# A change to a kernel

A Trainium2 kernel in raw Bass. Each change is traced through the code before it is run; then its result is given, and at the end why.

## The inputs

From the reference program:

~~~python
D_MODEL = 1024
BATCH = 1
SEQ = 512
DEPTH = 1
CHUNK = 64
Q_BLOCK = 128
SB_HEADS = 8
SB_HEAD_DIM = 64
SB_WIDTH = SB_HEADS * SB_HEAD_DIM
GLA_HEADS = 4
GLA_KEY_WIDTH = D_MODEL // 2
GLA_VALUE_WIDTH = D_MODEL
GLA_DK = GLA_KEY_WIDTH // GLA_HEADS
GLA_DV = GLA_VALUE_WIDTH // GLA_HEADS
GLA_GATE_RANK = 16
GLA_GATE_TAU = 16.0
D_FF = 4 * D_MODEL
EPS = 1e-6
SPLIT_SIZES = (SB_WIDTH, SB_WIDTH, SB_WIDTH,
               GLA_KEY_WIDTH, GLA_KEY_WIDTH, GLA_VALUE_WIDTH, GLA_VALUE_WIDTH, GLA_GATE_RANK,
               D_MODEL, D_MODEL)
D_IN = 3 * SB_WIDTH + 2 * GLA_KEY_WIDTH + 2 * GLA_VALUE_WIDTH + GLA_GATE_RANK + 2 * D_MODEL
DEPTH_2 = 2
N_MIXERS = 2
HEAD_DIM = 64
V_DIM = 2 * HEAD_DIM
N_HEADS = D_MODEL // V_DIM
QK_WIDTH = N_HEADS * 2 * HEAD_DIM
V_WIDTH = N_HEADS * V_DIM
ROT_DIM = HEAD_DIM // 4
ROPE_THETA = 500000.0
CONV_WIDTH = 3
CONV_DIM = D_MODEL
D_FF_2 = 4 * D_MODEL
N_ATTN = (DEPTH_2 + 1) // 2
N_CONV = DEPTH_2 // 2
def setup_inputs(seed=0):
    out = dict(first_inputs(seed))
    for name, value in second_inputs(seed + 1).items():
        if name != "x":
            out[name + "_2"] = value
    return out
def setup_inputs(seed=0):
    import zlib
    import numpy as np
    out = dict(_drawn_inputs(seed))
    spreads = {}
    factors = {'norm_mix': 2.86,
     'b_gate_up': 3.639,
     'gla_norm': 21.0,
     'norm_mlp': 25.29,
     'attn_lambda_q2_2': 8.0,
     'attn_lambda_k2_2': 7.622,
     'attn_subln_g_2': 11.337,
     'norm_mlp_pre_2': 2.909,
     'norm_mlp_post_2': 3.159,
     'attn_lambda_q1_2': 64.0,
     'attn_lambda_k1_2': 8.0,
     'norm_mixer_post_2': 2.866}
    for name, (base, spread) in spreads.items():
        noise = np.random.default_rng([zlib.crc32(name.encode()), seed]).standard_normal(out[name].shape)
        drawn = base * np.exp(spread * noise) if base else spread * noise
        out[name] = __import__('jax').numpy.asarray(drawn.astype(out[name].dtype))
    for name, factor in factors.items():
        out[name] = (out[name] * factor).astype(out[name].dtype)
    return out
~~~

## The kernel

This version passes the check below. Parts that the changes do not touch are left out, as marked.

~~~python
from contextlib import ExitStack
import numpy as np
import concourse.bass as bass
from concourse import mybir
F32 = mybir.dt.float32
F32R = mybir.dt.float32r
BF16 = mybir.dt.bfloat16
U8 = mybir.dt.uint8
ALU = mybir.AluOpType
ACT = mybir.ActivationFunctionType
AX = mybir.AxisListType
P = 128
SEQ = 512
D = 1024
TT = SEQ // P
KT = D // P
# ... lines 17 to 21 left out
GLA_HEADS, GLA_DK, GLA_DV, GLA_RANK, GLA_TAU = 4, 128, 256, 16, 16.0
# ... lines 23 to 25 left out
N_GAINS = 2 + 1 + GLA_HEADS + 3 * KT
# ... lines 27 to 32 left out
C_GQ, C_GK, C_GV, C_GOUT, C_LOW = 1536, 2048, 2560, 3584, 4608
# ... lines 34 to 63 left out
def shape_constants():
# ... lines 65 to 75 left out
    for base in (0, DIFF_DIM):
        for part, sign in ((0, -1.0), (half, 1.0)):
            cos[base + part:base + part + half] = np.cos(ang)
            sin[base + part:base + part + half] = sign * np.sin(ang)
# ... lines 80 to 87 left out
def build(nc, w, out):
    ph, n_quads, n_blocks = plan()
    ctx = ExitStack()
    with ctx:
# ... lines 92 to 96 left out
        def sem(name):
            sems[name] = ctx.enter_context(nc.semaphore(name))
            return sems[name]
        x_r = twin("x_r", [P, TT * D], F32R)
        x_tm = sb("x_tm", [P, TT, D])
        a_hi = sb("a_hi", [P, KT, SEQ], F32R)
        a_lo = sb("a_lo", [P, KT, SEQ], F32R)
        h_hi_f = twin("h_hi_f", [P, KT * SEQ], F32)
        h_hi = sb("h_hi", [P, KT, SEQ], F32R)
        h_lo_f = twin("h_lo_f", [P, KT * SEQ], F32)
        h_lo = sb("h_lo", [P, KT, SEQ], F32R)
# ... lines 108 to 110 left out
        y_r = twin("y_r", [P, TT * D], F32R)
# ... lines 112 to 121 left out
        causal_b = sb("causal_b", [P, P], BF16)
        strict_b = sb("strict_b", [P, P], BF16)
        gains = sb("gains", [P, N_GAINS + 1])
        b_gate = gains[:, 3:7]
        convw = gains[:, 7:31].rearrange("p (a b) -> p a b", a=3)
        small = sb("small", [P, 256])
        stat = sb("stat", [P, 7, DIFF_HEADS * TT])
        ps = ctx.enter_context(nc.psum_tensor("ps", [P, 8, 512], F32))
        psf = ps[:].rearrange("p b n -> p (b n)")
        xf = x_tm[:].rearrange("p a b -> p (a b)")
        yf = y_tm[:].rearrange("p a b -> p (a b)")
        hhf = h_hi[:].rearrange("p a b -> p (a b)")
        hlf = h_lo[:].rearrange("p a b -> p (a b)")
        qkf = qk[:].rearrange("p a b -> p (a b)")
        y_fm = yf.rearrange("p (a b) -> p a b", a=KT)
        ident = consts[:, K_ID:K_ID + P]
# ... lines 138 to 146 stand in the diff
        gain_rows = tmp[:, P:2 * P]
        tmp4 = tmp.rearrange("p (a b) -> p a b", a=4)
        junk = qkf[:, 0:1024]
        g_add, g_turn = qkf[:, 7168:8192], qkf[:, 6144:7168]
        y_gained = qkf[:, 1024:1024 + TT * D].rearrange("p (a b) -> p a b", a=TT)
        sb_own = [t % 2 == 1 or t == 0 for t in range(SB_HEADS)]
        sb_sp = [h_hi_f[:, 2048:4096] if own else yf[:, 2048:4096] for own in sb_own]
        sb_lo = [hhf[:, 2048:4096] if own else y_r[:, 2048:4096] for own in sb_own]
        sb_t, sb_w, sb_wlo = ([z_[:, 0:TRI] for z_ in v] for v in (sb_sp, sb_sp, sb_lo))
        sb_hi = hhf[:, 0:2048]
        sb_whi = sb_hi[:, 0:TRI]
        sbv_hi = arena_r[:, 0:2048].rearrange("p (a b) -> p a b", a=TT)
        sbv_lo = arena_r[:, 2048:4096].rearrange("p (a b) -> p a b", a=TT)
        o_sb = tmp4
        o_hi, o_lo = sbv_hi, sbv_lo
        g_q, g_k = h_lo_f[:, 0:2048], h_lo_f[:, 2048:4096]
        g_f = [qkf[:, 4096:6144], qkf[:, 6144:8192], h_hi_f[:, 0:2048], h_hi_f[:, 2048:4096]]
        g_at = yf[:, 2048:4096]
        g_kt = h_hi_f[:, 0:1536]
        g_state = [h_hi_f[:, 2048:3072], h_hi_f[:, 3072:4096], yf[:, 0:1024]]
        g_o = [h_lo_f[:, 2048:3072], h_lo_f[:, 3072:4096], yf[:, 1024:2048], yf[:, 2048:3072]]
        silu = arena[:, 0:4096].rearrange("p (a b) -> p a b", a=TT)
        ahf = a_hi[:].rearrange("p a b -> p (a b)")
        alf = a_lo[:].rearrange("p a b -> p (a b)")
# ... lines 171 to 173 left out
        pair_hi = [z_.rearrange("p (a b) -> p a b", a=4) for z_ in (y_r[:, 0:2048], hhf[:, 0:2048])]
        pair_raw = [z_.rearrange("p (a b) -> p a b", a=4) for z_ in (yf[:, 2048:4096], h_hi_f[:, 2048:4096])]
        pair_lo = [z_.rearrange("p (a b) -> p a b", a=4) for z_ in (y_r[:, 2048:4096], hhf[:, 2048:4096])]
        pair_v = [[hlf[:, 2048 * u + 1024 * z_:2048 * u + 1024 * (z_ + 1)].rearrange("p (i n) -> p i n", i=TT) for z_ in range(2)]
                  for u in range(2)]
        o_tm = [qkf[:, SEQ * t:SEQ * (t + 1)] for t in range(DIFF_HEADS)]
        ot_hi = [arena_r[:, 2560:3072], arena_r[:, 3584:4096]] + [a_hi[:, t] for t in range(2, DIFF_HEADS)]
        ot_lo = [arena_r[:, 3072:3584], qkrf[:, 7680:8192]] + [a_lo[:, t] for t in range(2, DIFF_HEADS)]
# ... lines 182 to 199 left out
        low_in = sem("low_in")
# ... lines 201 to 204 left out
        up_in = sem("up_in")
# ... lines 206 to 234 left out
        low_split, low_mm, low_out, up_mm = sem("low_split"), sem("low_mm"), sem("low_out"), sem("up_mm")
# ... lines 236 to 257 left out
        turn_base, n = {}, 0
        for name, k in turns.items():
            turn_base[name] = n
            n += k
        turn_banks = {"h": 0, "o_gla": ph["proj_sb"].b % 2, "h_mlp0": ph["mlp0"].b % 2,
                      "h_mix1": ph["qkv"].b % 2, "h_mlp1": ph["mlp1"].b % 2,
                      "h_conv": ph["conv_in"].b % 2, "h_mlp2": ph["mlp2"].b % 2}
        G_GLA, G_SUBLN = 0, 2
        GAIN_LOADS = 4
        SB_Z, SIDE = 2048, 7
        DIFF_S = [{3: 1024 + 512 * c, 2: 2048 + 512 * c, 0: 2432 + 512 * c, 1: 3072 + 256 * c} for c in range(2)]
        DIFF_TURN, DIFF_OUT = 1024, 7
        first_pair, first_part = ph["qkv"].q, ph["w_o_first"].q
        bank_done, bank_free, u_out, u_read, silu_done = sem("bank_done"), sem("bank_free"), sem("u_out"), sem("u_read"), sem("silu_done")
        go_out = sem("go_out")
        clamped = sem("clamped")
        last_tap = sem("last_tap")
# ... lines 275 to 280 stand in the diff
            def __call__(self, ins):
                self.n += 1
                ins.then_inc(self.sm, 1)
                self.eng.wait_ge(self.sm, self.n)
        def slot_fill(p, blk, qi):
            if p.quads == 1:
                return (p.q + blk + 2) // 2 + 1
            assert p.q % 2 == 0
            return p.q // 2 + blk + 2
        def tok_block(dst, blk):
            return dst[:, :, bass.ds(blk * NBLK, NBLK)]
        def fm_tiles(dst, blk, c):
            return dst.rearrange("p (a b) -> p a b", a=8)[:, 4 * blk + 2 * c:4 * blk + 2 * c + 2]
        def fm_block(dst, blk):
            return dst.rearrange("p (a b) -> p a b", a=8)[:, 4 * blk:4 * blk + 4]
        def clear_y(eng, n):
            nc.vector.memset(yf, 0.0).then_inc(y_clear, 1)
            eng.wait_ge(y_clear, n)
        woven = [(name, blk) for name in WOVEN for blk in range(ph[name].blocks)]
        woven_quads = [(g, qi) for g, (name, blk) in enumerate(woven) for qi in range(ph[name].quads)]
# ... lines 301 to 332 left out
        def pairs(eng, p, blocks=None, peel=0):
# ... lines 334 to 337 left out
            left = blocks - peel
            if left == 2:
                yield peel
            elif left > 2:
# ... lines 342 to 345 left out
        def _(sp):
# ... lines 347 to 373 left out
            w_in = w["w_in"][0]
            p = ph["sb_qk"]
            for half in range(2):
                for i in (2 * half, 2 * half + 1):
                    sp.dma_start(x_tm[:, i], w["x"][0, P * i:P * (i + 1), :]).then_inc(x_in[i], 16)
                load_quad(p, 0, 0, half, cols(w_in, C_SBQ))
            load(p, 1, 1, cols(w_in, C_SBQ))
            stream("sb_v", cols(w_in, C_SBV))
            stream("g_qk", cols(w_in, C_GQ))
            stream("g_v", cols(w_in, C_GV))
            stream("gate_sb", cols(w_in, C_GATE_SB))
            stream("proj_sb", cols(w["w_proj_sb"][0]))
            stream("g_out", cols(w_in, C_GOUT))
            stream("gate_gla", cols(w_in, C_GATE_GLA))
# ... lines 388 to 393 left out
            for p in range(PAIRS):
                for z_ in range(3):
                    n = first_pair + 3 * p + z_
                    cs = slice(D * z_ + PAIR_COLS * p, D * z_ + PAIR_COLS * (p + 1))
                    load_one(n, w_raw[:, n % 2].rearrange("p a n -> p (a n)").rearrange("p (k n) -> p k n", k=KT),
# ... lines 399 to 417 left out
        def _(pool):
            dma = pool.dma_start
            pstep = Steps(pool, pool_step)
            def gain_row(dst, name, row=None):
                src = w[name] if row is None else w[name][row]
                dma(dst, src.rearrange("(a n) -> a n", a=1).partition_broadcast(P)).then_inc(grow_in, 16)
# ... lines 424 to 430 left out
                for pair in ((0, 1), (2, 3)):
                    for n in (add, turn_):
                        for i in pair:
                            if n is not None:
                                refine(name, n, i)
            pstep(nc.gpsimd.memset(halves, -0.5))
            rows = [(w["gla_norm"][0].rearrange("(k p) -> k p", p=P), 2), (w["attn_subln_g_2"], 1),
                    (w["b_gate_up"][0].rearrange("(k p) -> k p", p=P), GLA_HEADS),
                    (w["conv_w_2"][0].rearrange("c (k p) -> (c k) p", p=P), 3 * KT)]
            r = 0
            for src, n in rows:
                dma(gain_rows[r:r + n], src).then_inc(gains_in, 16)
                r += n
            assert r == N_GAINS
            refine_tiles("h")
            dma(consts[:, K_ID + P:K_STRICT + P], w["shape_consts"][:, K_ID + P:K_STRICT + P]).then_inc(consts_in, 16)
# ... lines 447 to 455 stand in the diff
                nc.gpsimd.tensor_tensor(sp[:, AFTER[0] + P:AFTER[0] + 2 * P], sp[:, COL[1] + P:COL[1] + 2 * P],
                                        sp[:, COL[2]:COL[2] + P], ALU.add)
                for j in range(3):
                    last = nc.gpsimd.tensor_copy(sp[:, AFTER[j]:AFTER[j] + P], sp[:, COL[j + 1]:COL[j + 1] + P])
                last.then_inc(sp_after, 1)
            def level_diff(n):
                h = 1 << n
                pool.wait_ge(sb_pv, 6 if n == 0 else SB_HEADS)
                if n == 1:
                    pool.wait_ge(osb_lo, TT)
                if n >= 4:
                    pool.wait_ge(g_mm, n - 2)
                b2 = b_cum.rearrange("p (m two n) -> p m two n", two=2, n=h)
                f2 = g_f[n % 4].rearrange("p (m two n) -> p m two n", two=2, n=h)
                mid = b2[:, :, 0, h - 1:h].to_broadcast([P, 2048 // (2 * h), h])
                nc.gpsimd.tensor_tensor(f2[:, :, 1], b2[:, :, 1], mid, ALU.subtract)
                nc.gpsimd.tensor_tensor(f2[:, :, 0], mid, b2[:, :, 0], ALU.subtract).then_inc(g_diff, 1)
# ... lines 473 to 487 left out
            dma(x_tm[:], w["x"][0].rearrange("(i p) n -> p i n", p=P)).then_inc(x_again, 16)
# ... lines 489 to 496 left out
            dma(tmp[:, 0:2 * SEQ], w["shape_consts"][:, K_COS:K_MASKS]).then_inc(tables_in, 16)
            for n, name in enumerate(("q1", "k1", "q2", "k2")):
                dma(lam_in[:, n], w[f"attn_lambda_{name}_2"].partition_broadcast(P)).then_inc(tables_in, 16)
            half = ROT // 2
            pool.wait_ge(rot_clear, 2)
            for p in range(PAIRS):
                for z_ in range(2):
                    pool.wait_ge(raw_out, 4 * p + 2 * z_ + 2)
                    if p:
                        pool.wait_ge(rope_done, 2 * p + z_ - 1)
                    r2 = rot[z_].rearrange("p (a b) -> p a b", a=2)
                    for base in (0, DIFF_DIM):
                        for a, b in ((0, half), (half, 0)):
                            dma(r2[base + a:base + a + half],
                                pair_raw[p % 2][base + b:base + b + half, 2 * z_:2 * z_ + 2]).then_inc(swapped[z_], 16)
# ... lines 512 to 528 left out
        def _(pe):
            mm = nc.tensor.matmul
# ... lines 531 to 553 left out
            def ordered_block(p, blk, u, hi, lo, name):
# ... lines 555 to 558 left out
                def tile(j, qi, part=range(QUAD)):
                    s = slot_of(p, u, qi)
                    js = slice(P * j, P * (j + 1))
                    for a in part:
                        k = QUAD * qi + a
                        for x, (left, right) in enumerate(((hi[:, k, js], w_hi[:, s, a]), (hi[:, k, js], w_lo[:, s, a]),
                                                           (lo[:, k, js], w_hi[:, s, a]))):
                            last = mm(ps[:, bank0 + j], left, right, start=(k == 0 and x == 0), stop=(k == KT - 1 and x == 2))
# ... lines 567 to 582 left out
            def multiply(hi, lo, s, qi, bank0, quads, token_major, halves=False):
                for a in range(QUAD):
                    k = QUAD * qi + a
                    for j in range(4):
# ... lines 587 to 591 left out
                        for x, (left, right) in enumerate(parts):
                            last = mm(ps[:, bank0 + j], left, right, start=(k == 0 and x == 0),
                                      stop=(k == QUAD * quads - 1 and x == 2), skip_group_check=halves)
                return last
            def multiply_ordered(hi, lo, s, bank0):
                for j in range(TT):
                    js = slice(P * j, P * (j + 1))
                    for a in range(QUAD):
                        k = QUAD + a
                        for x, (left, right) in enumerate(((hi[:, k, js], w_hi[:, s, a]), (hi[:, k, js], w_lo[:, s, a]),
                                                           (lo[:, k, js], w_hi[:, s, a]))):
                            last = mm(ps[:, bank0 + j], left, right, start=False, stop=(a == QUAD - 1 and x == 2))
# ... lines 604 to 606 left out
            def multiply_half(hi, lo, s, bank0, half, ks=range(QUAD), qi=0):
                ts_ = slice(SEQ // 2 * half, SEQ // 2 * (half + 1))
                for a in ks:
                    k = QUAD * qi + a
                    for j in range(4):
                        js = slice(P * j, P * (j + 1))
                        for x, (left, right) in enumerate(((w_hi, hi), (w_hi, lo), (w_lo, hi))):
                            last = mm(ps[:, bank0 + j, ts_], left[:, s, a, js], right[:, k, ts_],
                                      start=(half == 0 and k == 0 and x == 0), stop=False, skip_group_check=True)
                return last
            def half_pass(s, qi, bank0, half, x, js=range(4)):
                left, right = ((w_hi, a_hi), (w_hi, a_lo), (w_lo, a_hi))[x]
                ts_ = slice(SEQ // 2 * half, SEQ // 2 * (half + 1))
                for j in js:
                    for a in range(QUAD):
                        last = mm(ps[:, bank0 + j, ts_], left[:, s, a, P * j:P * (j + 1)], right[:, QUAD * qi + a, ts_],
# ... lines 623 to 639 left out
            def begin_h():
# ... lines 641 to 659 left out
                multiply(a_hi, a_lo, s1, 1, bank0, 2, False, True).then_inc(quad_done, 1)
# ... lines 661 to 690 left out
            A, H = (a_hi, a_lo), (h_hi, h_lo)
# ... lines 692 to 718 left out
            for _ in range(10):
                mm(ps[:, 0, 0:P], ident, ident, start=True, stop=True, skip_group_check=True)
# ... lines 721 to 723 left out
            for qi in range(2):
# ... lines 725 to 727 left out
                multiply(hi=a_hi, lo=a_lo, s=slot_of(p, 0, qi), qi=qi, bank0=4 * (p.b % 2), quads=2,
                         token_major=True).then_inc(quad_done, 1)
                if qi == 0:
                    pe.wait_ge(banks_free, p.b)
                    pe.wait_ge(gains_in, GAIN_LOADS * 16)
                    nc.tensor.transpose(ps[:, SIDE, 0:N_GAINS], gain_rows[0:N_GAINS],
                                        ident[0:N_GAINS, 0:N_GAINS]).then_inc(gains_turned, 1)
            def woven_piece(m, j):
# ... lines 736 to 748 left out
                for a in range(QUAD):
# ... lines 750 to 756 left out
                    for x, (left, right) in enumerate(parts):
                        last = mm(ps[:, j], left, right, start=(k == 0 and x == 0), stop=(k == QUAD * quads - 1 and x == 2))
# ... lines 759 to 770 left out
            def sb_scores(t):
# ... lines 772 to 775 left out
                for j in (0, 1, 3, 2):
                    out_ = z[:, COL[j]:COL[j] + SEQ - P * j]
                    js = slice(P * j, P * (j + 1))
                    for x, (k_, q_) in enumerate(((kh, qh), (kh, ql), (kl, qh))):
                        mm(out_, k_[:, js], q_[:, P * j:], start=(x == 0 and j != 3), stop=True, skip_group_check=True)
                for j in range(TT):
                    last = mm(z[:, COL[j]:COL[j] + P], ident_b[:], strict_b[:], start=False, stop=True, skip_group_check=True)
                last.then_inc(z_ready, 1)
            def sb_sums(t):
                pe.wait_ge(sp_lo, t + 1)
                for part in (sb_hi, sb_lo[t]):
                    for c, n in ((0, 512), (512, 512), (1024, 256)):
                        mm(z[:, c:c + n], ntri[:], part[:, c:c + n], start=False, stop=True, skip_group_check=True)
                    for j in range(3):
                        n, c = SEQ - P * (j + 1), COL[j] + P
                        last = mm(z[:, c:c + n], nones[:], part[:, AFTER[j]:AFTER[j] + n], start=False, stop=True,
                                  skip_group_check=True)
                last.then_inc(c_ready, 1)
            def sb_values(t):
                pe.wait_ge(sbw_lo, t + 1)
                if t:
                    pe.wait_ge(osb_out, t)
                else:
                    pe.wait_ge(u_out, GLA_HEADS)
                vs = slice(P * (t // 2), P * (t // 2 + 1))
                for j in range(TT):
                    ws = slice(COL[j], COL[j] + SEQ - P * j)
                    for x, (v_, w_) in enumerate(((sbv_hi, sb_whi), (sbv_hi, sb_wlo[t]), (sbv_lo, sb_whi))):
                        last = mm(ps[:, SIDE, P * j:], v_[:, j, vs], w_[:, ws], start=(j == 0 and x == 0), stop=True,
                                  skip_group_check=True)
# ... lines 806 to 823 stand in the diff
            for h in range(GLA_HEADS):
                feed(1)
                gate_up(h)
            for t in range(SB_HEADS):
                if t:
                    feed(4)
                sb_sums(t)
                feed(1)
                if t < SB_HEADS - 1:
                    sb_scores(t + 1)
                feed(1)
                sb_values(t)
            def level(n):
                if n:
                    pe.wait_ge(g_fac, n)
                    pe.wait_ge(g_sel, n)
                else:
                    pe.wait_ge(w_exp, SB_HEADS)
                    pe.wait_ge(osb_out, SB_HEADS)
                left, right = (g_k, g_q) if n == 0 else (g_f[(n - 1) % 4], g_f[(n - 1) % 4])
                for m in range(16):
                    ms = slice(P * m, P * (m + 1))
                    last = mm(psf[:, 2048 + P * m:2048 + P * (m + 1)], left[:, ms], right[:, ms], start=True, stop=True)
                last.then_inc(g_mm, 1)
            def state_parts(c, col):
                for h in range(GLA_HEADS):
                    m = 3 * h + c
                    last = mm(psf[:, col + GLA_DV * h:col + GLA_DV * (h + 1)], g_kt[:, P * m:P * (m + 1)],
                              x_tm[:, c, GLA_DV * h:GLA_DV * (h + 1)], start=True, stop=True)
                return last
            def gla_out(c):
# ... lines 855 to 857 left out
                for h in range(GLA_HEADS):
                    dst = ps[:, 6 - 2 * (c % 2) + h // 2, GLA_DV * (h % 2):GLA_DV * (h % 2 + 1)]
                    col = SEQ * h + P * c
                    last = mm(dst, g_at[:, col:col + P], x_tm[:, c, GLA_DV * h:GLA_DV * (h + 1)], start=True, stop=(c == 0))
                    if c:
                        last = mm(dst, g_q[:, col:col + P], g_state[c - 1][:, GLA_DV * h:GLA_DV * (h + 1)], start=False, stop=True)
# ... lines 864 to 920 left out
            multiply(a_hi, a_lo, slot_of(p, 0, 1), 1, bank0, 2, False, True).then_inc(quad_done, 1)
# ... lines 922 to 925 left out
            pair_w = [[z_[:, u].rearrange("p a n -> p (a n)").rearrange("p (k n) -> p k n", k=KT) for z_ in (w_hi, w_lo)]
                      for u in range(2)]
            def pair_pass(z_, half, x, fs=range(2)):
                ts_ = slice(SEQ // 2 * half, SEQ // 2 * (half + 1))
                wh, wl = pair_w[(first_pair + z_) % 2]
                left, right = ((wh, a_hi), (wh, a_lo), (wl, a_hi))[x]
                for f in fs:
                    for k in range(KT):
                        last = mm(ps[:, 2 * z_ + f, ts_], left[:, k, P * f:P * (f + 1)], right[:, k, ts_],
# ... lines 935 to 956 left out
            for z_ in range(2):
                for f in range(2):
                    for x in range(1 - z_, 3):
                        last = pair_pass(z_, 1, x, (f,))
                    last.then_inc(quad_done if f else pair_bank, 1)
            def pair_piece(m, c):
                p, z_ = m // 3, m % 3
# ... lines 964 to 968 left out
                if c % 2 == 0:
                    if z_:
                        pe.wait_ge(raw_out, 4 * p + 2 * (z_ - 1) + bank + 1)
                    else:
                        pe.wait_ge(v_lo, 2 * (p - 1) + bank + 1)
                if z_ < 2:
                    fs = slice(P * bank, P * (bank + 1))
                    for k in range(4 * (c % 2), 4 * (c % 2) + 4):
                        for x, (left, right) in enumerate(((wh, a_hi), (wh, a_lo), (wl, a_hi))):
                            last = mm(ps[:, bank], left[:, k, fs], right[:, k], start=(k == 0 and x == 0), stop=(k == KT - 1 and x == 2))
                else:
                    js = slice(P * c, P * (c + 1))
                    out_ = ps[:, bank, PAIR_COLS * (c % 2):PAIR_COLS * (c % 2 + 1)]
                    for k in range(KT):
                        for x, (left, right) in enumerate(((a_hi, wh), (a_hi, wl), (a_lo, wh))):
                            last = mm(out_, left[:, k, js], right[:, k], start=(c % 2 == 0 and k == 0 and x == 0), stop=True,
# ... lines 985 to 992 left out
            def part(blk, j, ks):
                s = (first_part + blk) % 2
                js = slice(P * j, P * (j + 1))
                for k in ks:
                    for x, (left, right) in enumerate(((ot_hi[k], w_hi), (ot_hi[k], w_lo), (ot_lo[k], w_hi))):
                        last = mm(ps[:, j % 2], left[:, js], right[:, s, k], start=(k == 0 and x == 0), stop=(k == QUAD - 1 and x == 2))
                return last
            def part_piece(blk, j):
# ... lines 1001 to 1008 left out
                part(blk, j, range(QUAD)).then_inc(quad_done if j == TT - 1 else part_bank, 1)
            def diff_scores(t):
# ... lines 1011 to 1018 left out
                for steps in (((3, 3), (2, 1)), ((1, 2), (0, 0))):
                    for i0, i1 in steps:
                        for x, (zq, zk) in enumerate(((pair_hi, pair_hi), (pair_hi, pair_lo), (pair_lo, pair_hi))):
                            for c, i in enumerate((i0, i1)):
# ... lines 1023 to 1025 left out
                                mm(psf[:, DIFF_S[c][i]:DIFF_S[c][i] + n], zq[u][rows, f, P * i:P * (i + 1)], zk[u][rows, 2 + f, 0:n],
                                   start=starts, stop=True, skip_group_check=True)
                    for both in steps:
                        for c, i in enumerate(both):
                            col = DIFF_S[c][i] + P * i
                            last = mm(psf[:, col:col + P], ident_b[:], causal_b[:], start=False, stop=True, skip_group_check=True)
# ... lines 1032 to 1041 left out
            def diff_values(t):
# ... lines 1043 to 1048 left out
                for j in range(TT):
                    ws = slice(COL[j], COL[j] + SEQ - P * j)
                    for x, (left, right) in enumerate(((vh, pt_f), (vl, pt_f), (vh, pt_l))):
                        last = mm(ps[:, DIFF_OUT, P * j:], left[:, j, vs], right[:, ws], start=(j == 0 and x == 0), stop=True,
# ... lines 1053 to 1081 left out
            for j in range(2):
                part(0, j, range(0, 2))
            diff_scores(6)
            diff_back(5)
            for j in range(2):
                part(0, j, range(2, QUAD)).then_inc(part_bank, 1)
# ... lines 1088 to 1101 left out
            def rest(blk, j, ks):
                s = slot_of(p, blk, 0)
                js = slice(P * j, P * (j + 1))
                for k in ks:
                    for x, (left, right) in enumerate(((ot_hi[k], w_hi), (ot_hi[k], w_lo), (ot_lo[k], w_hi))):
                        last = mm(ps[:, 4 * blk + j], left[:, js], right[:, s, k - QUAD], start=(k == QUAD and x == 0),
                                  stop=(k == KT - 1 and x == 2))
# ... lines 1109 to 1138 left out
            for _ in range(8):
                mm(ps[:, 0, 0:P], ident, ident, start=True, stop=True, skip_group_check=True)
# ... lines 1141 to 1151 left out
        def _(act):
            step = Steps(act, act_step)
            def split(p, blk, u, qi):
# ... lines 1155 to 1159 left out
                nc.scalar.activation(w_hi[:, s], w_raw[:, s], ACT.Copy).then_inc(hi_ready, 1)
            def first_split(s):
                act.wait_ge(raw_full[s], 16)
                nc.scalar.activation(w_hi[:, s], w_raw[:, s], ACT.Copy).then_inc(hi_ready, 1)
# ... lines 1164 to 1184 left out
            def round_chunk(n, src, dst):
                act.wait_ge(chunk_f32, n)
                nc.scalar.activation(dst, src, ACT.Copy).then_inc(chunk_hi, 1)
# ... lines 1188 to 1214 left out
            def high(name, i):
                for half in range(2):
                    act.wait_ge(turned, turn_base[name] + 2 * i + half + 1)
                    nc.scalar.activation(a_hi[:, 4 * half:4 * half + 4, P * i:P * (i + 1)],
                                         ps[:, tile_bank(name, i, half)].rearrange("p (a b) -> p a b", a=4),
                                         ACT.Copy).then_inc(turned_hi, 1)
# ... lines 1221 to 1276 left out
                return lambda: split(p, p.blocks - 1, 1, qi)
            def turned_out(name, gain, dst):
                for k in range(turns[name]):
                    act.wait_ge(turned, turn_base[name] + k + 1)
                    src = ps[:, turn_bank(name, k)]
                    g = gain(k)
                    if g is None:
                        last = nc.scalar.activation(dst[:, k], src, ACT.Copy)
                    else:
                        last = nc.scalar.activation(dst[:, k], src, ACT.Copy, scale=g)
                    last.then_inc(turned_hi, 1)
            act.dma_start(consts[:, K_ID:K_ID + P], w["shape_consts"][:, K_ID:K_ID + P]).then_inc(ident_in, 16)
            act.dma_start(g_turn, w["norm_mix"][0].rearrange("(a n) -> a n", a=1).partition_broadcast(P)).then_inc(mix_row_in, 16)
            nc.scalar.preload_act_table_set("natural_log_exp_and_others")
            begin_h()
            def sbq_round(blk, bank0):
                nc.scalar.activation(qk_r[:, blk:16:4], ps[:, bank0:bank0 + 4], ACT.Copy,
# ... lines 1294 to 1300 stand in the diff
            def split_quad(n):
                s = n % 2
                act.wait_ge(raw_full[s], 16 * (n // 2 + 1))
                act.wait_ge(quad_done, n - 1)
                nc.scalar.activation(w_hi[:, s], w_raw[:, s], ACT.Copy).then_inc(hi_ready, 1)
            def sb_soft(t):
                act.wait_ge(z_ready, t + 1)
                if t and sb_own[t] == sb_own[t - 1]:
                    act.wait_ge(sb_pv, t)
                elif t:
                    act.wait_ge(sb_pv, t - 1)
                d = sb_t[t]
                nc.scalar.activation(d, z, ACT.Abs).then_inc(sb_abs, 1)
                act.wait_ge(sb_abs, t + 1)
                nc.scalar.activation(d, d, ACT.Exp, scale=-1.0).then_inc(sb_exp, 1)
                act.wait_ge(sb_exp, t + 1)
                nc.scalar.activation(d, d, ACT.Ln, bias=1.0).then_inc(soft_log, 1)
# ... lines 1318 to 1321 left out
            def sb_round(t):
                act.wait_ge(sp_summed, t + 1)
                act.wait_ge(sp_after, t + 1)
                if t:
                    act.wait_ge(sb_pv, t)
                nc.scalar.activation(sb_hi, sb_sp[t], ACT.Copy).then_inc(sp_hi, 1)
            def gate_chain(d, made):
                step(nc.scalar.activation(d, d, ACT.Exp, scale=-1.0))
                step(nc.scalar.activation(d, d, ACT.Ln, bias=1.0))
                nc.scalar.activation(d, d, ACT.Exp, scale=-1.0).then_inc(made, 1)
            def gate_tiles(tiles, g):
                group_moved(act, g)
                gate_chain(fm_block(tiles, woven[g][1]), gates_made)
            def silu_gate(blk):
                act.wait_ge(clamped, blk + 1)
                gate_chain(tmp, gates_made)
            def level_exp(n):
# ... lines 1339 to 1344 stand in the diff
                act.wait_ge(up_mm, h + 1)
                nc.scalar.activation(u_gate[:, SEQ * h:SEQ * (h + 1)], ps[:, SIDE], ACT.Identity,
                                     bias=b_gate[:, h:h + 1]).then_inc(u_out, 1)
            for t in range(SB_HEADS):
                n = 6 + 3 * (t // 2)
                sb_weights(t)
                if t == SB_HEADS - 1:
                    break
                if t % 2 == 0:
                    split_quad(n + 2)
                sb_soft(t + 1)
                if t % 2:
                    split_quad(n + 4)
                sb_round(t + 1)
                if t % 2 == 0:
                    split_quad(n + 3)
# ... lines 1361 to 1370 left out
            for k in range(TT):
                nc.scalar.activation(o_hi[:, k], o_sb[:, k], ACT.Copy).then_inc(osb_hi, 1)
# ... lines 1373 to 1404 left out
            def gla_high(i):
                for half in range(2):
                    act.wait_ge(turned, turn_base["o_gla"] + 2 * i + half + 1)
                    src = ps[:, 6 - 2 * (i % 2) + half].rearrange("p (a b) -> p a b", a=4)
                    for n in range(2):
                        last = nc.scalar.activation(a_hi[:, 4 * half + n:4 * half + 4:2, P * i:P * (i + 1)], src[:, n:4:2],
                                                    ACT.Copy, scale=gains[:, G_GLA + n:G_GLA + n + 1])
# ... lines 1412 to 1431 left out
            def pair_raw_out(p, z_, f):
                act.wait_ge(quad_done if f else pair_bank, first_pair + 3 * p + z_ + 1 if f else 3 * p + z_ + 1)
                if p >= 2 and f == 0 and z_ == 0:
                    act.wait_ge(s_mm, 4 * p - 4)
                nc.scalar.activation(pair_raw[p % 2][:, 2 * z_ + f], ps[:, 2 + f if (p, z_) == (0, 1) else f], ACT.Copy,
                                     scale=1.0 if z_ else DIFF_DIM ** -0.5).then_inc(raw_out, 1)
            def pair_round(p, z_):
                act.wait_ge(rope_done, 2 * p + z_ + 1)
                nc.scalar.activation(pair_hi[p % 2][:, 2 * z_:2 * z_ + 2], pair_raw[p % 2][:, 2 * z_:2 * z_ + 2],
                                     ACT.Copy).then_inc(qk_hi, 1)
            def pair_v_hi(p, b):
# ... lines 1443 to 1445 left out
                nc.scalar.activation(pair_v[p % 2][0][:, 2 * b:2 * b + 2], ps[:, b].rearrange("p (i n) -> p i n", i=2),
                                     ACT.Copy).then_inc(v_hi, 1)
# ... lines 1448 to 1455 left out
            def diff_round(t):
                act.wait_ge(p_turned, t + 1)
                nc.scalar.activation(pt_f, psf[:, DIFF_TURN:DIFF_TURN + TRI], ACT.Copy).then_inc(pt_hi, 1)
# ... lines 1459 to 1461 left out
            def o_copy(t):
                act.wait_ge(o_mm, t + 1)
                nc.scalar.activation(o_tm[t], ps[:, DIFF_OUT], ACT.Copy).then_inc(o_copied, 1)
# ... lines 1465 to 1469 left out
            def o_high(t, bank):
                act.wait_ge(o_turned, t + 1)
                nc.scalar.activation(ot_hi[t], ps[:, bank], ACT.Copy, scale=gains[:, N_GAINS:N_GAINS + 1]).then_inc(ot_high, 1)
            def part_move(blk, j):
# ... lines 1474 to 1477 left out
                nc.scalar.activation(y_tm[:, j, NBLK * blk:NBLK * (blk + 1)], ps[:, j % 2],
                                     ACT.Copy).then_inc(part_out if j < TT - 1 else banks_free, 1)
# ... lines 1480 to 1555 left out
            def conv_hi(blk, bank0):
                if blk in (2, 3):
                    act.wait_ge(banks_free, p.b + blk + 1)
                    for a in range(4):
                        k = 4 * (blk - 2) + a
                        nc.scalar.activation(qk[:, 8 + k], y_fm[:, k], ACT.Copy, scale=convw[:, 2, k:k + 1]).then_inc(last_tap, 1)
# ... lines 1562 to 1573 left out
        def _(dve):
            step = Steps(dve, dve_step)
            tt, ts, stt = nc.vector.tensor_tensor, nc.vector.tensor_scalar, nc.vector.scalar_tensor_tensor
            def split(p, blk, u, qi):
# ... lines 1578 to 1581 left out
                tt(w_lo[:, s], w_raw[:, s], w_hi[:, s].bitcast(F32), ALU.subtract).then_inc(lo_ready, 1)
            def first_split(s):
                dve.wait_ge(hi_ready, s + 1)
                tt(w_lo[:, s], w_raw[:, s], w_hi[:, s].bitcast(F32), ALU.subtract).then_inc(lo_ready, 1)
# ... lines 1586 to 1615 left out
            def lo_chunk(n, src, hi, dst):
                dve.wait_ge(chunk_hi, n)
                tt(dst, src, hi.bitcast(F32), ALU.subtract).then_inc(chunk_lo, 1)
            def mlp(name, chunks, exps, acc, first_tile):
                p = ph[name]
                def rounds(r, tail=False):
                    for u in range(4):
# ... lines 1623 to 1649 left out
                        for c in range(2):
# ... lines 1651 to 1653 left out
                            tt(h_lo[:, ks], tmp4[:, 2 * c:2 * c + 2], h_hi[:, ks].bitcast(F32), ALU.subtract).then_inc(chunk_lo, 1)
# ... lines 1655 to 1671 left out
            def low(name, i):
                for half in range(2):
                    dve.wait_ge(turned_hi, turn_base[name] + 2 * i + half + 1)
                    cs = (slice(None), slice(4 * half, 4 * half + 4), slice(P * i, P * (i + 1)))
                    tt(a_lo[cs], ps[:, tile_bank(name, i, half)].rearrange("p (a b) -> p a b", a=4),
                       a_hi[cs].bitcast(F32), ALU.subtract).then_inc(turned_lo, 1)
# ... lines 1678 to 1765 left out
            def turned_out(name, gain, hi, lo):
                for k in range(turns[name]):
# ... lines 1768 to 1770 left out
                    if g is None:
                        last = tt(lo[:, k], src, hi[:, k].bitcast(F32), ALU.subtract)
                    else:
                        last = stt(lo[:, k], src, g, hi[:, k].bitcast(F32), ALU.mult, ALU.subtract)
                    last.then_inc(turned_lo, 1)
            dve.wait_ge(mix_row_in, 16)
            begin_h()
            def sbq_lo_part(blk, bank0):
                dve.wait_ge(qkv_hi, blk + 1)
                stt(qk_r[:, 2 + blk:16:4], ps[:, bank0:bank0 + 4], 1.0 if blk else SB_DIM ** -0.5,
                    qk_r[:, blk:16:4].bitcast(F32), ALU.mult, ALU.subtract).then_inc(banks_free, 1)
            def sbv_lo_part(blk, bank0):
                dve.wait_ge(qkv_hi, 3)
                tt(sbv_lo, ps[:, bank0:bank0 + 4], sbv_hi.bitcast(F32), ALU.subtract).then_inc(banks_free, 1)
            phase("sb_qk", sbq_lo_part)
            dve.wait_ge(consts_in, 48)
            dve.wait_ge(ident_in, 16)
            nc.vector.tensor_copy(ntri[:], consts[:, K_NTRI:K_NTRI + P]).then_inc(consts_r, 1)
            nc.vector.tensor_copy(nones[:], consts[:, K_NONE:K_NONE + P]).then_inc(consts_r, 1)
            nc.vector.tensor_copy(ident_b[:], ident).then_inc(consts_r, 1)
            nc.vector.tensor_copy(causal_b[:], tmp[:, 0:P]).then_inc(consts_r, 1)
# ... lines 1792 to 1798 stand in the diff
            nc.vector.tensor_copy(gains[:, 0:N_GAINS], ps[:, SIDE, 0:N_GAINS]).then_inc(gains_out, 1)
            dve.wait_ge(gains_out, 1)
            step(ts(gains[:, N_GAINS:N_GAINS + 1], gains[:, G_SUBLN:G_SUBLN + 1], 1.0 - LAMBDA_INIT, None, ALU.mult))
            split(p, 0, 0, 1)
            dve.wait_ge(quad_done, quad_at(p, 0, 2))
            sbv_lo_part(0, 4 * (p.b % 2))
            z = psf[:, SB_Z:SB_Z + TRI]
            def split_quad(n):
                s = n % 2
                dve.wait_ge(hi_ready, n + 1)
                tt(w_lo[:, s], w_raw[:, s], w_hi[:, s].bitcast(F32), ALU.subtract).then_inc(lo_ready, 1)
            def sb_softplus(t):
                dve.wait_ge(soft_log, t + 1)
                stt(sb_sp[t][:, 0:TRI], z, 0.0, sb_t[t], ALU.max, ALU.add).then_inc(sp_made, 1)
                dve.wait_ge(sp_made, t + 1)
                tile = lambda c: sb_sp[t][:, c:c + P]
                tt(tile(AFTER[1] + P), tile(COL[2] + P), tile(COL[3]), ALU.add).then_inc(sp_pair, 1)
                dve.wait_ge(sp_pair, t + 1)
                tt(tile(AFTER[0] + 2 * P), tile(COL[1] + 2 * P), tile(AFTER[1] + P), ALU.add).then_inc(sp_summed, 1)
            def sb_softplus_lo(t):
                dve.wait_ge(sp_hi, t + 1)
                tt(sb_lo[t], sb_sp[t], sb_hi.bitcast(F32), ALU.subtract).then_inc(sp_lo, 1)
            def sb_weights_lo(t):
                dve.wait_ge(w_exp, t + 1)
                tt(sb_wlo[t], sb_w[t], sb_whi.bitcast(F32), ALU.subtract).then_inc(sbw_lo, 1)
            def sb_out(t):
                dve.wait_ge(sb_pv, t + 1)
                rows = slice(SB_DIM * (t % 2), SB_DIM * (t % 2) + SB_DIM)
                nc.vector.tensor_copy(o_sb[rows, t // 2], ps[rows, SIDE]).then_inc(osb_out, 1)
            def move(g, j):
# ... lines 1829 to 1831 left out
                if name == "g_qk":
                    dst = (g_k if blk else g_q)[:, SEQ * j:SEQ * (j + 1)]
                    ins = nc.vector.tensor_copy(dst, src) if blk else ts(dst, src, GLA_DK ** -0.5, None, ALU.mult)
# ... lines 1835 to 1837 left out
                    ins = nc.vector.tensor_copy(silu[:, j, NBLK * blk:NBLK * (blk + 1)], src)
                elif name == "proj_sb":
                    dve.wait_ge(gates_made, blk + 1)
                    d = fm_block(gates_sb, blk)[:, j]
                    ins = tt(d, src, d, ALU.mult)
                else:
                    tiles = gates_sb if name == "gate_sb" else gates_gla
                    ins = ts(fm_block(tiles, blk)[:, j], src, GATE_MIN, None, ALU.max)
                ins.then_inc(banks_free if (g, j) == (len(woven) - 1, 3) else bank_free, 1)
            def gate_sum():
                dve.wait_ge(gate_log, 1)
                step(stt(u_gate, u_gate, 0.0, u_abs, ALU.min, ALU.subtract))
            def gate_keep():
                step(nc.vector.memset(keep, 1.0))
                step(nc.vector.memset(keep.rearrange("p (m n) -> p m n", n=P)[:, :, 0:1], 0.0))
            def gate_scan():
# ... lines 1854 to 1861 stand in the diff
                sb_weights_lo(t)
                split_quad(n + 2)
                if t == 0:
                    move(g, 0)
                    move(g, 1)
                sb_softplus(t + 1)
                sb_out(t)
                if t:
                    move(g, 0)
                    move(g, 1)
                sb_softplus_lo(t + 1)
                move(g, 2)
                move(g, 3)
                split_quad(n + 3)
                sb_weights_lo(t + 1)
                sb_softplus(t + 2)
# ... lines 1878 to 1937 left out
            for k in range(TT):
                dve.wait_ge(osb_hi, k + 1)
                tt(o_lo[:, k], o_sb[:, k], o_hi[:, k].bitcast(F32), ALU.subtract).then_inc(osb_lo, 1)
# ... lines 1941 to 1969 left out
            tt(g_f[(LEVELS + 1) % 4].rearrange("p (m n) -> p m n", n=P), b_chunk[:, :, P - 1:P].to_broadcast([P, 16, P]), b_chunk,
               ALU.subtract).then_inc(g_diff, 1)
# ... lines 1972 to 2007 left out
            def gla_high(i):
                for half in range(2):
                    dve.wait_ge(turned, turn_base["o_gla"] + 2 * i + half + 1)
                    src = ps[:, 6 - 2 * (i % 2) + half].rearrange("p (a b) -> p a b", a=4)
                    for n in range(2):
                        last = ts(a_hi[:, 4 * half + n:4 * half + 4:2, P * i:P * (i + 1)], src[:, n:4:2],
                                  gains[:, G_GLA + n:G_GLA + n + 1], None, ALU.mult)
                    last.then_inc(turned_hi, 1)
            def gla_low(i):
                for half in range(2):
                    dve.wait_ge(turned_hi, turn_base["o_gla"] + max(4, 2 * i + half + 1))
                    src = ps[:, 6 - 2 * (i % 2) + half].rearrange("p (a b) -> p a b", a=4)
                    for n in range(2):
                        cs = (slice(None), slice(4 * half + n, 4 * half + 4, 2), slice(P * i, P * (i + 1)))
                        last = stt(a_lo[cs], src[:, n:4:2], gains[:, G_GLA + n:G_GLA + n + 1], a_hi[cs].bitcast(F32),
                                   ALU.mult, ALU.subtract)
# ... lines 2024 to 2078 left out
            def rope(p, z_):
                sw = rot[z_].rearrange("p (a b) -> p a b", a=2)
                tiles = pair_raw[p % 2][:, 2 * z_:2 * z_ + 2]
                dve.wait_ge(swapped[z_], 64 * (p + 1))
# ... lines 2083 to 2085 left out
            def pair_low(p, z_):
                dve.wait_ge(qk_hi, 2 * p + z_ + 1)
                ks = slice(2 * z_, 2 * z_ + 2)
                tt(pair_lo[p % 2][:, ks], pair_raw[p % 2][:, ks], pair_hi[p % 2][:, ks].bitcast(F32), ALU.subtract).then_inc(qk_lo, 1)
            def pair_v_lo(p, b):
                dve.wait_ge(v_hi, 2 * p + b + 1)
                vh, vl = pair_v[p % 2]
                tt(vl[:, 2 * b:2 * b + 2], ps[:, b].rearrange("p (i n) -> p i n", i=2), vh[:, 2 * b:2 * b + 2].bitcast(F32),
                   ALU.subtract).then_inc(v_lo, 1)
# ... lines 2095 to 2113 left out
            def diff_low(t):
                dve.wait_ge(pt_hi, t + 1)
                tt(pt_l, psf[:, DIFF_TURN:DIFF_TURN + TRI], pt_f.bitcast(F32), ALU.subtract).then_inc(pt_lo, 1)
# ... lines 2117 to 2138 left out
            def o_low(t, bank):
                dve.wait_ge(ot_high, t + 1)
                stt(ot_lo[t], ps[:, bank], gains[:, N_GAINS:N_GAINS + 1], ot_hi[t].bitcast(F32), ALU.mult, ALU.subtract).then_inc(ot_low, 1)
# ... lines 2142 to 2150 left out
            step(tt(lam[:, 4:5], lam[:, 3:4], lam[:, 2:3], ALU.subtract))
            step(ts(lam[:, 5:6], lam[:, 4:5], LAMBDA_INIT, None, ALU.subtract))
# ... lines 2153 to 2253 left out
_INS = ["x", "norm_mix", "w_in", "w_gate_up", "b_gate_up", "gla_norm", "w_proj_sb", "w_proj_gla", "w_out", "norm_mlp",
# ... lines 2255 to 2269 left out
~~~

## The check

Each version is built for the chip and then run in the instruction-level simulator with its race detector on. The run must end, and the outputs must be finite and agree with the reference within bounds. A version can fail by a data race, a semaphore race, a deadlock, NaN or inf, wrong values, a read of memory that it has not written, or a refusal by the build. The simulator fills memory that was never written with NaN and refuses most reads of bytes that still belong to an earlier tile.

## Change 1, to the kernel above

~~~diff
--- before.py
+++ after.py
@@ -138,9 +138,11 @@
         strict = consts[:, K_STRICT:K_STRICT + P]
         b_cum = yf[:, 0:2048]
         tmp = arena[:, 4096:6144]
-        low_raw, low_hi, low_lo = yf[:, 0:1024], y_r[:, 1024:2048], y_r[:, 2048:3072]
-        w_up16 = yf[0:GLA_RANK, 3072:3584]
-        low_t = yf[0:GLA_RANK, 3584:4096]
+        low_raw = yf[:, 0:1024].rearrange("p (a b) -> p a b", a=KT)
+        low_f = y_r[:, 1024:2048]
+        low_w = y_r[:, 1024:2048].rearrange("p (a b) -> p a b", a=KT)
+        up_f, up_w = yf[:, 3072:3584], y_r[:, 2048:2560]
+        low_t = y_r[:, 3584:4096]
         u_gate, u_abs, keep = yf[:, 0:2048], xf[:, 0:2048], xf[:, 0:2048]
         lam_in = arena[:, 2560:2560 + 4 * DIFF_DIM].rearrange("p (a b) -> p a b", a=4)
         masks_f = arena[:, 0:(LEVELS + 1) * P]
@@ -275,6 +277,7 @@
         gates_made = sem("gates_made")
         gains_turned, gains_out = sem("gains_turned"), sem("gains_out")
         low_split_hi, sem_grstd = sem("low_split_hi"), sem("gla_rstd_ready")
+        low_clear, up_hi, up_lo, low_rest = sem("low_clear"), sem("up_hi"), sem("up_lo"), sem("low_rest")
         class Steps:
             def __init__(self, eng, sm):
                 self.eng, self.sm, self.n = eng, sm, 0
@@ -447,9 +450,12 @@
             dma(tmp[:, 0:P], w["shape_consts"][:, K_CAUSAL:K_CAUSAL + P]).then_inc(consts_in, 16)
             dma(masks_f, w["shape_consts"][:, K_MASKS:K_ALL]).then_inc(consts_in, 16)
             pool.wait_ge(turned, turn_base["h"] + 8)
-            dma(low_raw.rearrange("p (a b) -> p a b", a=KT),
-                w["w_in"][0][:, C_LOW:C_LOW + P].rearrange("(a p) n -> p a n", p=P)).then_inc(low_in, 16)
-            dma(w_up16, w["w_gate_up"][0]).then_inc(up_in, 16)
+            dma(low_raw, w["w_in"][0][:, C_LOW:C_LOW + P].rearrange("(a p) n -> p a n", p=P)).then_inc(low_in, 16)
+            nc.gpsimd.memset(low_f, 0.0).then_inc(low_clear, 1)
+            nc.gpsimd.memset(up_f, 0.0).then_inc(low_clear, 1)
+            pool.wait_ge(low_clear, 2)
+            for part in range(4):
+                dma(up_f[32 * part:32 * part + GLA_RANK], w["w_gate_up"][0]).then_inc(up_in, 16)
             def sb_after(t):
                 pool.wait_ge(sp_made, t + 1)
                 sp = sb_sp[t]
@@ -806,18 +812,18 @@
                 last.then_inc(sb_pv, 1)
             def gate_low():
                 pe.wait_ge(low_split, 1)
-                hi8, lo8 = (z_.rearrange("p (a b) -> p a b", a=KT) for z_ in (low_hi, low_lo))
                 for k in range(KT):
-                    for x, (left, right) in enumerate(((hi8, a_hi), (hi8, a_lo), (lo8, a_hi))):
-                        last = mm(ps[:, SIDE], left[:, k], right[:, k], start=(k == 0 and x == 0), stop=(k == KT - 1 and x == 2))
+                    for x, right in enumerate((a_hi, a_lo)):
+                        last = mm(ps[:, SIDE], low_w[:, k], right[:, k], start=(k == 0 and x == 0), stop=(k == KT - 1 and x == 1))
                 last.then_inc(low_mm, 1)
             def gate_up(h):
                 if h:
                     pe.wait_ge(u_out, h)
                 else:
-                    pe.wait_ge(low_out, 1)
-                    pe.wait_ge(up_in, 16)
-                mm(ps[:, SIDE], w_up16[:, GLA_DK * h:GLA_DK * (h + 1)], low_t, start=True, stop=True).then_inc(up_mm, 1)
+                    pe.wait_ge(low_out, 2)
+                    pe.wait_ge(low_rest, 1)
+                    pe.wait_ge(up_lo, 1)
+                mm(ps[:, SIDE], up_w[:, GLA_DK * h:GLA_DK * (h + 1)], low_t, start=True, stop=True).then_inc(up_mm, 1)
             sb_scores(0)
             pe.wait_ge(gains_out, 1)
             gate_low()
@@ -1294,7 +1300,10 @@
                                      scale=1.0 if blk else SB_DIM ** -0.5).then_inc(qkv_hi, 1)
             phase("sb_qk", sbq_round)
             act.wait_ge(low_in, 16)
-            nc.scalar.activation(low_hi, low_raw, ACT.Copy).then_inc(low_split_hi, 1)
+            act.wait_ge(low_clear, 1)
+            nc.scalar.activation(low_w[:, :, 0:GLA_RANK], low_raw[:, :, 0:GLA_RANK], ACT.Copy).then_inc(low_split_hi, 1)
+            act.wait_ge(up_in, 64)
+            nc.scalar.activation(up_w, up_f, ACT.Copy).then_inc(up_hi, 1)
             act.wait_ge(low_split, 1)
             phase("sb_v", lambda blk, bank0: nc.scalar.activation(sbv_hi, ps[:, bank0:bank0 + 4], ACT.Copy).then_inc(qkv_hi, 1))
             z = psf[:, SB_Z:SB_Z + TRI]
@@ -1339,6 +1348,9 @@
                 act.wait_ge(g_diff, n + 1)
                 nc.scalar.activation(g_f[n % 4], g_f[n % 4], ACT.Exp, scale=1.0 / GLA_TAU).then_inc(g_exp, 1)
             sb_soft(0)
+            act.wait_ge(low_mm, 1)
+            nc.scalar.activation(low_t[0:64], ps[0:64, SIDE], ACT.Copy).then_inc(low_out, 1)
+            nc.scalar.activation(low_t[96:P], ps[0:32, SIDE], ACT.Copy).then_inc(low_out, 1)
             sb_round(0)
             act.wait_ge(gains_out, 1)
             for h in range(GLA_HEADS):
@@ -1792,7 +1804,10 @@
             ts(strict_b[:], strict, 1.0, 1e30, ALU.subtract, ALU.mult).then_inc(consts_r, 1)
             step(nc.vector.tensor_copy(masks[:].rearrange("p a b -> p (a b)"), masks_f))
             dve.wait_ge(low_split_hi, 1)
-            tt(low_lo, low_raw, low_hi.bitcast(F32), ALU.subtract).then_inc(low_split, 1)
+            tt(low_w[:, :, 32:32 + GLA_RANK], low_raw[:, :, 0:GLA_RANK], low_w[:, :, 0:GLA_RANK].bitcast(F32),
+               ALU.subtract).then_inc(low_split, 1)
+            dve.wait_ge(up_hi, 1)
+            tt(up_w[96:P], up_f[96:P], up_w[96:P].bitcast(F32), ALU.subtract).then_inc(up_lo, 1)
             p = ph["sb_v"]
             split(p, 0, 0, 0)
             dve.wait_ge(gains_turned, 1)
@@ -1854,8 +1869,8 @@
                 nc.vector.tensor_tensor_scan(b_cum, keep, u_gate, 0.0, ALU.mult, ALU.add).then_inc(b_ready, 1)
                 dve.wait_ge(b_ready, 1)
             sb_softplus(0)
-            dve.wait_ge(low_mm, 1)
-            nc.vector.tensor_copy(low_t, ps[0:GLA_RANK, SIDE]).then_inc(low_out, 1)
+            dve.wait_ge(low_out, 1)
+            tt(low_t[64:96], ps[0:32, SIDE], low_t[0:32].bitcast(F32), ALU.subtract).then_inc(low_rest, 1)
             sb_softplus_lo(0)
             for t in range(0, SB_HEADS, 4):
                 n, g = 6 + 3 * (t // 2), 3 * t // 4
~~~

### Trace

1. The diff, hunk by hunk.
- Names: `low_raw` is yf 0:1024. `low_f`/`low_w` are y_r 1024:2048. `up_f` is yf 3072:3584, `up_w` is y_r 2048:2560, and `low_t` is y_r 3584:4096 on all 128 partitions.
- Semaphores: `low_clear`, `up_hi`, `up_lo` and `low_rest` are new.
- Pool: two memsets, a wait, and four DMAs into `up_f` rows 0, 32, 64, 96 (+16), with `up_in` rising to 64.
- PE: `gate_low` makes 16 matmuls into bank 7 (SIDE). `gate_up` contracts 128 rows and waits `low_out` 2, `low_rest` 1, `up_lo` 1.
- ACT before `sb_v`: it writes `low_w[:, :, 0:16]` and `up_w`.
- ACT after `sb_soft(0)`: two reads of bank 7 go into `low_t`.
- DVE before `sb_v`: it writes `low_w[:, :, 32:48]` and `up_w[96:P]`.
- DVE after `sb_softplus(0)`: one read of bank 7 goes into `low_t[64:96]`.

2. Arithmetic of the packing. Stationary columns 0:16 hold W_hi and columns 32:48 hold W_lo; the rest are zero. Bank 7 rows 0:16 therefore hold W_hi(a_hi+a_lo), and rows 32:48 hold W_lo(a_hi+a_lo). Call the first A and the second B. `low_t` rows 0:16 = round(A), 32:48 = round(B), 64:80 = A − round(A), 96:112 = round(A). `up_w` rows 0, 32 and 64 hold U_hi, and row 96 holds U_lo. The sum is U_hi(A+B) + U_lo·round(A), up to small terms. The precision matches a three-term split.

3. Are the padding rows written before they are read? The memset covers all of `low_f`, so `low_w` columns 16:32 and 48:128 are zero. Bank 7 rows 16:32 and 48:64 then come out zero. `low_t` is written over 0:64, 64:96 and 96:128, which is all 128 rows. `up_f` is cleared whole, and `up_w` is rounded whole from it. `low_raw[:, :, 0:16]` lies within the loaded part. No unwritten byte reaches a matmul.

4. Order of the clears. Pool issues `memset(low_f)` and `memset(up_f)`, each incrementing `low_clear`, and then `pool.wait_ge(low_clear, 2)` precedes the four DMAs. ACT waits `low_clear` 1: could the second memset meet it first? The Trainium skill states that a Pool instruction completes only when all eight cores are done and that each core takes instructions in order, so the second cannot complete first. ACT writes `low_w` columns 0:16 after that. DVE writes 32:48 after `low_split_hi`, so it too follows the clear. Closed.

5. The four DMAs share `up_in`. The only printed wait is `act.wait_ge(up_in, 64)`, the full total 4 × 16, which no partial mix can meet. Closed by that line.

6. Overlaps in y. Sixteen columns per k of `low_w` fit within 128 × 8 = 1024 columns. The ranges 0:1024, 1024:2048, 2048:2560, 3072:3584 and 3584:4096 are disjoint. Later, `u_gate` (0:2048) is written by ACT after `up_mm` 1. That follows `gate_low`, and the DVE read of `low_raw` precedes `low_split`.
The `sb_sp[2]` region is yf 2048:4096, over `up_w`, `up_f` and `low_t`. ACT reaches `sb_soft(2)` only after its loop has waited `up_mm` 4, so every `gate_up` read is complete. DVE's writes there follow `soft_log` 3. Closed.
The earlier users of y in `begin_h` are left out; the printed guard is `pool.wait_ge(turned, turn_base["h"] + 8)`.

7. Deadlock. ACT goes `low_split_hi`, `up_in`, `up_hi`, then waits `low_split`. DVE waits `low_split_hi`, increments `low_split`, waits `up_hi`, increments `up_lo`. Pool's DMAs need only `turned` and `low_clear`. Later, PE needs `gains_out` and `low_split` for `gate_low`. ACT then needs `low_mm`, DVE needs `low_out`, and `gate_up(0)` needs `low_out` 2, `low_rest` and `up_lo`. `sb_round(0)` needs `sp_summed`, which `sb_softplus(0)` gives before DVE waits on `low_out`. There is no cycle.

8. Operands. The compute operands' start partitions are 0, 64 and 96, with counts 32, 64 or 128 from 0 and 32 from the others. `up_f[96:P]` and `up_w[96:P]` start in one quadrant. `tt(low_t[64:96], ps[0:32, SIDE], low_t[0:32])` has one PSUM input and one SBUF input, and its output lies in another quadrant; the skill's model for Vector instructions treats the output quadrant separately. Matmul operands are all F32R with K = 128 and N = 512, which is one bank. The skill does not say whether a Pool memset takes an F32R output; its four-byte zero is an exact value.

9. Bank 7 after `low_mm`. ACT issues:
`nc.scalar.activation(low_t[0:64], ps[0:64, SIDE], ACT.Copy).then_inc(low_out, 1)`
`nc.scalar.activation(low_t[96:P], ps[0:32, SIDE], ACT.Copy).then_inc(low_out, 1)`
DVE does `dve.wait_ge(low_out, 1)` and then reads `ps[0:32, SIDE]`. Data is safe: `low_t[0:32]` is finished at count 1. But does anything order the DVE read against ACT's second read? At `low_out` = 1 only the first activation is done. The second is next on ACT with no wait, and it streams 512 elements of bank 7, quadrant 0. DVE reads that same bank and quadrant under that same count. `low_rest` is waited on by PE, not by ACT, so the two reads are unordered both ways.

10. Does a read against a read matter? The Trainium skill's PSUM page says any two different engines on one bank and 32-partition quadrant collide, ScalarE-read with VectorE-read included, with an error and wrong data. Disjoint columns would not save it, and here the columns are equal. The printed older pairs are ordered: `sbq_lo_part` waits `qkv_hi`, `diff_low` waits `pt_hi` for the whole read, and `o_low` waits `ot_high`.

11. Do they overlap in time? If `low_mm` comes late, DVE is already parked at its wait and starts during ACT's second copy, an overlap of several hundred nanoseconds. If `low_mm` comes before ACT finishes `sb_soft(0)`, DVE is still in `sb_softplus(0)` (1280 elements at one per cycle, plus two adds), and ACT may finish both copies first. A check by ordering sees the gap on every schedule; one by timing sees it only in the first case.

12. The rest of bank 7. `gate_up(0)` writes it after `low_out` 2 and `low_rest` 1, so both engines are done. `gate_low` writes it after `gains_out`. `sb_values(0)` follows `u_out`. These are ordered.

13. Forecast. Arithmetic, coverage, semaphore totals and liveness hold. The one fault is the unordered ACT and DVE access to bank 7, quadrant 0, caused by a wait at 1 where two activations read the bank. It should show as a PSUM bank conflict. The doubt is whether two reads, perhaps apart in time, are reported. A refusal over the F32R memset is a lesser risk.

Verdict before the run: it fails with a data race (chance of passing: 45 in 100).

### Result

The version was refused by the build.

~~~text
AssertionError: memset: ap has dtype dt.float32r, which MEMSET cannot write (the compiler back end fails NEFF generation with NCC_IXCG864, an ISA check); memset a float32 bitcast of the access pattern instead, ap.bitcast(dt.float32), which fills it with the constant's float32 bits (a float32r matmul truncates the low 12 mantissa bits of whatever the tile holds)
  line 2282, in kernel: build(nc, args, out)
  line 420, in build: @block.gpsimd
  line 454, in _: nc.gpsimd.memset(low_f, 0.0).then_inc(low_clear, 1)
~~~

## Trying a fix

Steps 8 and 13 raised this only as a doubt. `low_f = y_r[:, 1024:2048]` is float32r because `y_r` is an F32R twin, and `nc.gpsimd.memset(low_f, 0.0)`, added by the change, hands that dtype to MEMSET, which cannot write it. The message names that call at line 454. The repair must still clear the padding columns, so the memset takes `low_f.bitcast(F32)`: same bytes, and zero loses nothing to truncation. The other new memset is legal, since `up_f` is a slice of `yf`, which is F32. The refusal also hides the gap of steps 9 and 10: DVE waits `low_out` 1 while the second ACT copy may still read bank 7, quadrant 0. Waiting for 2 puts both copies before the DVE read.

~~~diff
--- before.py
+++ after.py
@@ -452,5 +452,5 @@
             pool.wait_ge(turned, turn_base["h"] + 8)
             dma(low_raw, w["w_in"][0][:, C_LOW:C_LOW + P].rearrange("(a p) n -> p a n", p=P)).then_inc(low_in, 16)
-            nc.gpsimd.memset(low_f, 0.0).then_inc(low_clear, 1)
+            nc.gpsimd.memset(low_f.bitcast(F32), 0.0).then_inc(low_clear, 1)
             nc.gpsimd.memset(up_f, 0.0).then_inc(low_clear, 1)
             pool.wait_ge(low_clear, 2)
@@ -1870,5 +1870,5 @@
                 dve.wait_ge(b_ready, 1)
             sb_softplus(0)
-            dve.wait_ge(low_out, 1)
+            dve.wait_ge(low_out, 2)
             tt(low_t[64:96], ps[0:32, SIDE], low_t[0:32].bitcast(F32), ALU.subtract).then_inc(low_rest, 1)
             sb_softplus_lo(0)
~~~

MEMSET now sees float32 over the same range, so the build should go past line 454, and the padding columns stay zero. DVE reads SIDE only after both ACT copies; neither copy waits on DVE, so the larger count adds no cycle, and `gate_up(0)` already needs 2. What remains is a fault that the refusal hid: the wait for `low_clear` 1 with two Pool increments, an earlier user of y in left-out lines, or another operand rule. Chance of passing: 77 in 100.

The patched version passed the check.

The run confirms that the build takes the float32 view and that the simulator finds no fault in the patched version, which was not run on a chip. The bitcast cures the refusal with the same bytes cleared. The wait for 2 was not tested alone, so the run does not show that the check needed it. It gives up only the overlap of ACT's second copy with DVE's read of the same bank and quadrant. No other printed memset needs mending.

## Why change 1 failed

The rule that decides the case is the build's own, stated by its message: MEMSET cannot write a float32r output, whatever the constant. A slice keeps the dtype of the tensor it is cut from, and `y_r` is declared by `twin("y_r", [P, TT * D], F32R)`.

Before the change no printed memset whose target can be traced went through a slice of `y_r`; the printed clear of y, `nc.vector.memset(yf, 0.0)`, goes through `yf`.

On a chip. The build refuses this version, so no program exists and nothing reaches a chip.

The trace in hindsight. Step 8 let the exactness of a four-byte zero stand in for legality, and step 13 ranked the memset as "a lesser risk". The printed code gave a sign: `low_f` is a slice of `y_r`, declared F32R, while the printed memsets before the change whose targets can be traced (`yf`, `keep`) go through views outside the `F32R` twins; the definition of `halves` is left out. A refusal also comes before any simulated conflict, so the doubt deserved more weight. Step 13's "The one fault is the unordered ACT and DVE access" and the verdict of a data race were wrong.

Steps 9 and 10 named a second gap, in which ACT's second copy and DVE's read could meet in one bank and quadrant. The failing version never reached the simulator, so whether the check would report it is not shown. The patched version closes it with the wait for 2.

Step 4's wait for `low_clear` 1 stands in the patched version, which passed. The second memset's increment is safe there if it is ordered after the first one's, as that step argued.

To carry over. When a change adds a memset, trace its target back to the tensor's declaration: a float32r view is refused by the build, and a float32 bitcast of the same bytes is accepted.
